# A change to a kernel

A Trainium2 kernel in raw Bass. Each change is traced through the code before it is run; then its result is given, and at the end why.

## The inputs

From the reference program:

~~~python
D_MODEL = 1024
BATCH = 1
SEQ = 256
DEPTH = 2
N_GROUPS = 4
MIX_HEADS = 4
HEAD_DIM = D_MODEL // (N_GROUPS * MIX_HEADS)
GROUP_WIDTH = MIX_HEADS * HEAD_DIM
MIX_WIDTH = N_GROUPS * GROUP_WIDTH
Q_BLOCK = 128
MLSTM_CHUNK = 64
MLSTM_CONV = 4
NSA_CMP_BLOCK = 32
NSA_CMP_STRIDE = 16
NSA_SEL_BLOCK = 64
NSA_N_SEL = 16
NSA_WINDOW = 512
NUM_BUCKETS = 32
MAX_DISTANCE = 128
D_FF = 2816
N_EXPERTS = 8
TOP_K = 2
D_FF_EXPERT = 3584
MOE_ROW_BLOCK = 128
NORM_EPS = 1e-6
MASK_VALUE = 1e30
N_DENSE = (DEPTH + 1) // 2
N_MOE = DEPTH // 2
IN_WIDTHS = (2 * GROUP_WIDTH, GROUP_WIDTH, GROUP_WIDTH, 2 * MIX_HEADS,
             GROUP_WIDTH, GROUP_WIDTH, GROUP_WIDTH, MIX_HEADS,
             GROUP_WIDTH, GROUP_WIDTH, GROUP_WIDTH,
             GROUP_WIDTH, 6 * HEAD_DIM, 3 * MIX_HEADS)
IN_WIDTH = sum(IN_WIDTHS)
kernel_name = "hybrid_parallel_heads_mlstm_fox_sb_nsa_moe"
~~~

The reference program's inputs, by name, type and shape:

~~~text
x: float32 [1, 256, 1024]
c: float32 [1, 1024]
rel_bias: float32 [32, 4]
ada_w: float32 [2, 1024, 6144]
ada_b: float32 [2, 6144]
norm1_g: float32 [2, 1024]
norm2_g: float32 [2, 1024]
w_in: float32 [2, 1024, 3224]
w_out: float32 [2, 1024, 1024]
mlstm_conv_w: float32 [2, 4, 512]
mlstm_gate_b: float32 [2, 8]
mlstm_out_g: float32 [2, 256]
fox_f_b: float32 [2, 4]
fox_q_g: float32 [2, 64]
fox_k_g: float32 [2, 64]
nsa_q_g: float32 [2, 64]
nsa_k_g: float32 [2, 3, 64]
nsa_cmp_pos: float32 [2, 32, 64]
nsa_cmp_wk: float32 [2, 2048, 64]
nsa_cmp_wv: float32 [2, 2048, 64]
nsa_gate_b: float32 [2, 12]
ffn_wg: float32 [1, 1024, 2816]
ffn_wu: float32 [1, 1024, 2816]
ffn_wd: float32 [1, 2816, 1024]
moe_router_w: float32 [1, 1024, 8]
moe_router_b: float32 [1, 8]
moe_wg: float32 [1, 8, 1024, 3584]
moe_wu: float32 [1, 8, 1024, 3584]
moe_wd: float32 [1, 8, 3584, 1024]
~~~

## The kernel

This version passes the check below. Parts that the changes do not touch are left out, as marked.

~~~python
from contextlib import ExitStack
import concourse.bass as bass
from concourse import mybir
F32 = mybir.dt.float32
U32 = mybir.dt.uint32
ALU = mybir.AluOpType
ACT = mybir.ActivationFunctionType
AX = mybir.AxisListType
D = 1024
KC = D // 128
TT = 2
S = 256
DEPTH = 2
H = 4
# ... lines 15 to 17 left out
N_EXP = 8
# ... lines 19 to 21 left out
RING = 7
LOADS = 21
BLK = 128
OVER = 3
# ... lines 26 to 33 left out
CONST_W = _at
# ... lines 35 to 86 left out
assert sorted(i for k, i in PE_ORDER if k == "third") == list(range(NH)) and sum(k == "finish" for k, _ in DVE_ORDER) == 5
# ... lines 88 to 99 left out
FIRST_EXPERT = len(SEQ)
assert FIRST_EXPERT % RING == 0 and LOADS % RING == 0
class Step:
    def __init__(self, w, tile, y, loads, rounds, first, last, begin, end):
        self.w, self.tile, self.y, self.loads, self.rounds = w, tile, y, loads, rounds
        self.first, self.last, self.begin, self.end = first, last, begin, end
# ... lines 106 to 108 left out
def expert_steps(tile, rounds):
    return [Step(w, tile, 0, [3 * u + p for p in range(3)], rounds, True, True, u == 0, u == 6)
            for u, (_, w) in enumerate(FE_UNITS)]
class Ordered:
    def __init__(self, eng, own):
        self.eng, self.own, self.n, self.base = eng, own, {}, {}
    def __call__(self, ins, sem=None):
        sem = self.own if sem is None else sem
        key = id(sem)
        self.n[key] = self.n.get(key, 0) + 1
        ins.then_inc(sem, 1)
        self.eng.wait_ge(sem, self.n[key] + self.base.get(key, 0))
    def also(self, sem):
        self.n[id(sem)] = self.n.get(id(sem), 0) + 1
        self.eng.sem_inc(sem, 1)
def program(nc, t, out):
    ctx = ExitStack()
    with ctx:
        def sb(name, shape, dt=F32):
            return ctx.enter_context(nc.sbuf_tensor(name, shape, dt))
        def sem(name):
            return ctx.enter_context(nc.semaphore(name))
        ring = sb("ring", [128, RING, SLOT])
        wide = sb("wide", [128, 512])
        x = sb("x_res", [128, TT, D])
# ... lines 134 to 136 left out
        const = sb("const", [128, CONST_W])
# ... lines 138 to 140 left out
        table = sb("table", [32, H])
        onehot, future = (hT[0:p, 2 * k:2 * k + 2, :].rearrange("p a n -> p (a n)") for k, p in enumerate((32, H)))
        negm = sb("neg_m_run", [H, S])
        ccol = sb("c_col", [128, KC])
# ... lines 145 to 147 left out
        scaleA = sb("mod_scale", [128, 2, KC])
        gate = sb("gate_rows", [128, 2, D])
# ... lines 150 to 156 stand in the diff
        rs = sb("rstd", [128, 32])
        prob = sb("prob", [128, 2, 384])
# ... lines 159 to 166 left out
        reverse = pf[:, 384:512]
# ... lines 168 to 201 left out
        rw = sb("router_w", [128, KC, N_EXP])
# ... lines 203 to 209 left out
        lg, top8, topf, tw = listed(TT, N_EXP), listed(TT, 8), listed(TT, 8), listed(TT, 4)
        wts = listed(TT, N_EXP + 1)
        picked = listed(TT, N_EXP)
        rank = listed(TT, N_EXP + 1)
        wtmp = listed(40)
        overi = sb("overflow_experts", [1, 8], mybir.dt.int32)
        pick = [acc[:, 0, 256 * q:256 * q + 256].rearrange("p (t n) -> p t n", t=TT) for q in range(2)]
        pickT = [acc[:, 1, 256 * q:256 * q + 256].rearrange("p (t n) -> p t n", t=TT) for q in range(2)]
        ysb = fT[:, :, :].rearrange("p a n -> p (a n)")
        scratch = nc.dram_tensor("rel_scratch", [H, 512], F32)
        ps = [ctx.enter_context(nc.psum_tensor(f"bank{i}", [128, 512], F32)) for i in range(8)]
        def cst(name, p=128):
            a, w = CONST[name]
            return const[0:p, a:a + w]
        def prm(l, name, p0=0, p1=128):
            a, w = PAR[name]
            return par[p0:p1, l, a:a + w]
# ... lines 227 to 232 stand in the diff
        bias_ready = sem("bias_ready")
        gate_w_in = sem("gate_w_in")
# ... lines 235 to 237 left out
        out_saved = sem("out_saved")
        ring_full = [sem(f"ring_full{i}") for i in range(RING)]
        ring_free = [sem(f"ring_free{i}") for i in range(RING)]
        vec_seq = sem("vec_seq")
        act_seq = sem("act_seq")
# ... lines 243 to 305 left out
        wout_done = sem("wout_done")
        x_mixed = sem("x_mixed")
# ... lines 308 to 314 stand in the diff
        over_ready = sem("over_ready")
        x_final = sem("x_final")
# ... lines 317 to 321 left out
        def loaded(eng, n, base=0):
            eng.wait_ge(ring_full[slot_of(n)], base * 16 + 16 * (n // RING + 1))
        def slot_view(i, w):
            return ring[:, slot_of(i), 0:KC * w].rearrange("p (k n) -> p k n", k=KC)
        def slot_down(i, w):
            return ring[:, slot_of(i), 0:(w // 128) * D].rearrange("p (f n) -> p f n", n=D)
# ... lines 328 to 342 stand in the diff
                sp.dma_start(dst, src).then_inc(ring_full[slot_of(n)], 16)
            def swiglu_load(n, m, c0, w, j, base=0):
                if j < 2:
                    put(n, slot_view(n, w), m[:, c0:c0 + w].rearrange("(k p) n -> p k n", p=128), base)
                else:
                    put(n, slot_down(n, w), m[c0:c0 + w, :].rearrange("(f p) n -> p f n", p=128), base)
            def gate_weights(l):
                sp.dma_start(wgate[:, :, :], t["w_gates"][l].rearrange("(k p) n -> p k n", p=128)).then_inc(gate_w_in, 16)
            def side_loads(l):
                sp.dma_start(gate[:, 0, :], t["ada_b"][l:l + 1, 2 * D:3 * D].to_broadcast([128, D])).then_inc(layer_in, 16)
# ... lines 353 to 360 stand in the diff
                    sp.wait_ge(x_mixed, TT)
                    gate_weights(1)
# ... lines 363 to 370 left out
            sp.dma_start(rw[:, :, :], t["moe_router_w"][0].rearrange("(k p) n -> p k n", p=128)).then_inc(router_in, 16)
            experts = [t[n].rearrange("a e r c -> (a e r) c") for n in ("moe_wg", "moe_wu", "moe_wd")]
            def expert_loads(e, base):
                for u, (c0, w) in enumerate(FE_UNITS):
                    for j, rows in enumerate((D, D, D_FE)):
                        swiglu_load(3 * u + j, experts[j][bass.ds(e * rows, rows), :], c0, w, j, base)
            first = FIRST_EXPERT // RING
            with sp.Fori(0, N_EXP) as e:
# ... lines 379 to 390 stand in the diff
        def _(pool):
            do = Ordered(pool, pool_seq)
            for a in (vpad[:, :, :], vblk[:, :, :], pc[:, :, :, :]):
                do(nc.gpsimd.memset(a, 0.0))
            do(nc.gpsimd.memset(mv[:, :, :, DH:DH + 1], 1.0))
# ... lines 396 to 402 stand in the diff
                return act.activation(rs[0:p, 0:cols], small[0:p, 32:32 + cols], ACT.Exp, scale=-0.5)
# ... lines 404 to 410 stand in the diff
                if n == 0:
                    act.wait_ge(rel_ready, 1)
                    act.dma_start(scratch.ap(), relrow[:, :]).then_inc(rel_saved, 16)
                    act.dma_start(gate[:, 1, :], t["ada_b"][0:1, 5 * D:6 * D].to_broadcast([128, D])).then_inc(gate2_in, 16)
                if n == 2:
                    act.dma_start(gate[:, 1, :], t["ada_b"][1:2, 5 * D:6 * D].to_broadcast([128, D])).then_inc(gate2_in, 16)
# ... lines 417 to 421 left out
            def mixer(l):
                for n, (c, g) in enumerate(GROUPS):
# ... lines 424 to 426 left out
                    if c is None:
                        do(act.activation(graw[:, :], b[0:36, 0:S], ACT.Copy))
                        do(act.activation(ng[:, :, 0:12], b[:, 256:288].rearrange("p (a n) -> p a n", a=2)[:, :, 0:12], ACT.Copy), proj_evac)
                    elif c == 0:
                        do(act.activation(qkraw[:, 2 * g:2 * g + 2, 3:3 + S], halves, ACT.Copy), proj_evac)
                    elif c == 1:
                        do(act.activation(mv[:, g, :, 0:DH], b[:, 0:256].rearrange("p (h d) -> p h d", h=H), ACT.Copy))
                        do(act.activation(mo[:, g, :], b[:, 256:512], ACT.Copy), proj_evac)
                    elif c == 2:
                        do(act.activation(fqk[:, g, :, :], b[:, :].rearrange("p (h d) -> p h d", h=8), ACT.Copy), proj_evac)
                    elif c == 3:
                        do(act.activation(fv[:, g, :], b[:, 0:256], ACT.Copy), proj_evac)
                    elif c == 4:
                        do(act.activation(sT[:, 2 * g:2 * g + 2, :], halves, ACT.Copy, scale=1.0 if g else DH ** -0.5), proj_evac)
                    elif c == 5:
                        do(act.activation(sv[:, g, :], b[:, 0:256], ACT.Copy))
                        do(act.activation(nqk[:, g, 0:4, :], b[:, 256:512].rearrange("p (h d) -> p h d", h=H), ACT.Copy), proj_evac)
                    elif g == 0:
                        do(act.activation(kvT[:, :], b[:, 0:S], ACT.Copy), proj_evac)
                    else:
                        kv = b[:, 0:256].rearrange("p (a b d) -> p a b d", a=2, b=2)
                        do(act.activation(nqk[:, g - 1, 4:6, :], kv[:, :, 0, :], ACT.Copy))
                        do(act.activation(nqk[:, g - 1, 6, :], kv[:, 0, 0, :], ACT.Copy))
                        do(act.activation(nv[:, g - 1, :, :], kv[:, :, 1, :], ACT.Copy), proj_evac)
# ... lines 451 to 499 left out
                for k in ACT_CHUNKS:
                    act.wait_ge(mixT_done, KC * l + (k | 1) + 1)
                    do(act.activation(hT[:, k, :], ps[k // 2][:, 256 * (k % 2):256 * (k % 2) + 256], ACT.Copy,
                                      scale=prm(l, "out_g")[:, k:k + 1]), mixT_act)
            def swiglu(f, steps, base, do, after=lambda j: None):
                for j in range(len(steps) + 1):
                    if j < len(steps):
                        st = steps[j]
                        act.wait_ge(f["g"], base + j + 1)
                        if st.last:
                            act.sem_inc(ring_free[slot_of(st.loads[0])], 1)
                        if j:
                            act.wait_ge(f["h"], base + j)
                        do(act.activation(hsig[:, 0:st.w], ps[4][:, 0:st.w], ACT.Tanh, scale=0.5), f["tanh"])
                    if j:
                        w = steps[j - 1].w
                        act.wait_ge(f["T"], base + j)
                        if j >= 3:
                            act.wait_ge(f["d"], base + j - 2)
                        do(act.activation(hbT[:, (j - 1) % 2, 0:w], ps[6][:, 0:w], ACT.Copy), f["T_evac"])
                    after(j)
            def gathered_in(f, tile, count, do):
                act.wait_ge(f["gathered"], count)
# ... lines 523 to 531 stand in the diff
                act.wait_ge(rel_saved, 16)
                sc = scratch.ap()
                for h in range(H):
                    for col, w, at in ((0, 128, 128), (128, 256, 0)):
                        src = bass.AP(sc.tensor, h * 512 + at, [[1, 128], [1, w]])
                        act.dma_start(bias[:, h, col:col + w], src).then_inc(bias_in, 16)
            act.wait_ge(vec_seq, 1)
# ... lines 539 to 541 left out
            swiglu(ffn, dense_steps(), 0, do)
            norm(1, 0)
            mixer(1)
            norm(1, 1)
# ... lines 546 to 575 stand in the diff
            def transpose_norm(n):
                pe.wait_ge(xn_ready, n + 1)
# ... lines 578 to 582 left out
            def ada_reduce(l, c):
                pe.wait_ge(acc_ready, 12 * l + c + 1)
                if l:
                    pe.wait_ge(mod_evac, 12 * l + c)
                elif c >= 2:
                    pe.wait_ge(mod_evac, c - 1)
                b = ps[7] if l else ps[6 + c % 2]
                if c in (4, 5, 10, 11):
                    last = mm(b[:, :], ones_all, acc[:, c % 2, :], start=True, stop=True)
                else:
                    for q in range(4):
                        last = mm(b[:, q:q + 1], acc[:, c % 2, 128 * q:128 * q + 128], ones, start=True, stop=True)
# ... lines 595 to 601 stand in the diff
                pe.wait_ge(gate_w_in, 16 * (l + 1))
                for n, (c, g) in enumerate(GROUPS):
# ... lines 604 to 633 left out
                    if g == (2 if c == 6 else 1):
                        pe.wait_ge(proj_done, NG * l + n + 1)
                        pe.sem_inc(ring_free[slot_of(i)], 1)
# ... lines 637 to 641 left out
                                                           ident[0:w_, 0:w_])
                        last.then_inc(gate_T, 1)
# ... lines 644 to 655 stand in the diff
                            for q in range(2):
                                for tt in range(TT):
# ... lines 658 to 662 left out
                def first(i):
# ... lines 664 to 682 left out
                    else:
                        r = slice(DH * (h % 2), DH * (h % 2) + DH)
# ... lines 685 to 796 left out
                for half in range(2):
# ... lines 798 to 804 left out
                    pe.wait_ge(wout_done, 4 * l + 2 * half + 2)
                    pe.sem_inc(ring_free[slot_of(i)], 1)
            def swiglu(f, steps, base, before_up=lambda j: None, before_down=lambda j: None, after=lambda j: None):
                def up(j, part):
# ... lines 809 to 812 left out
                    if j:
                        pe.wait_ge(f["h"], base + j)
# ... lines 815 to 818 left out
                def turn(j):
                    pe.wait_ge(f["h"], base + j + 1)
# ... lines 821 to 823 left out
                def down(j):
                    st = steps[j]
                    nf = st.w // 128
                    if st.first:
                        loaded(pe, st.loads[2], st.rounds)
                    pe.wait_ge(f["T_evac"], base + j + 1)
                    for half in range(2):
                        for q in range(nf):
                            last = mm(ps[st.y + half][:, :], hbT[:, j % 2, 128 * q:128 * q + 128],
                                      slot_down(st.loads[2], st.w)[:, q, 512 * half:512 * half + 512],
                                      start=st.begin and q == 0, stop=st.end and q == nf - 1)
                    last.then_inc(f["d"], 1)
                def free_down(j):
                    if steps[j].last:
                        pe.wait_ge(f["d"], base + j + 1)
                        pe.sem_inc(ring_free[slot_of(steps[j].loads[2])], 1)
# ... lines 840 to 854 left out
            def gather(f, q, count, added=None):
                pe.wait_ge(f["onehot"], count)
                for tt in range(TT):
                    last = nc.tensor.transpose(ps[7][:, 128 * tt:128 * tt + 128], pick[q][:, tt, :], ident)
                last.then_inc(f["turned"], 1)
                if added is not None:
                    pe.wait_ge(f["added"], added)
                for k in range(KC):
                    for tt in range(TT):
                        last = mm(ps[2 + k // 4][:, 128 * (k % 4):128 * (k % 4) + 128], xn[:, tt, 128 * k:128 * k + 128],
# ... lines 865 to 878 stand in the diff
            transpose_norm(1)
            pe.wait_ge(hT_act, 8)
            pe.wait_ge(hT_vec, 8)
            swiglu(ffn, dense_steps(), 0, after=lambda j: ada_reduce(1, j - 2) if 2 <= j < 12 else None)
# ... lines 883 to 901 left out
            gather(moe, 0, 1)
            first = FIRST_EXPERT // RING
            with pe.Fori(0, N_EXP // 2) as i:
                def before_up(j):
                    if j in (0, 7):
                        pe.wait_ge(moe["in_act"], i * 2 + (j // 7 + 1))
# ... lines 908 to 915 stand in the diff
                        return
                    if u == 1:
                        scatter(moe, 1 - q, 0, i * 2 + (q + 1), i * 2 + (q + 1))
                    if u == 2:
                        scatter(moe, 1 - q, 1, i * 2 + (q + 1), i * 2 + (q + 1), i * 4 + (2 * q + 1))
                    if u == 3:
                        gather(moe, 1 - q, i * 2 + (q + 2), i * 4 + (2 * q + 2))
                swiglu(moe, expert_steps(0, i * 6 + first) + expert_steps(1, i * 6 + (first + 3)), i * 14, before_up, before_down, after)
            for half in range(2):
# ... lines 925 to 945 stand in the diff
            do(TS(cond[:, :], cond[:, :], 1.0, None, ALU.add))
            do(V.reciprocal(cond[:, :], cond[:, :]))
            do(TTop(cond[:, :], cond[:, :], ccol[:, :], ALU.mult))
            def ada_sum(l, c):
                i = AT[(l, "ada", c)]
                loaded(dve, i)
                if 12 * l + c >= 2:
                    dve.wait_ge(acc_reduced, 12 * l + c - 1)
                w, a = slot_view(i, 512), acc[:, c % 2, :]
                do(TS(a, w[:, 0, :], cond[:, 0:1], None, ALU.mult))
                for k in range(1, KC):
                    ins = STT(a, w[:, k, :], cond[:, k:k + 1], a, ALU.mult, ALU.add)
                    do(ins, acc_ready if k == KC - 1 else None)
                dve.sem_inc(ring_free[slot_of(i)], 1)
            def ada_take(l, c):
                dve.wait_ge(acc_reduced, 12 * l + c + 1)
                b = ps[7] if l else ps[6 + c % 2]
                if c in (4, 5, 10, 11):
                    if c == 4:
                        dve.wait_ge(layer_in, 48 * (l + 1))
                    if c == 10:
                        dve.wait_ge(gate2_in, 16 * (l + 1))
                    g = gate[:, c // 6, 512 * (c % 2):512 * (c % 2) + 512]
                    do(TTop(g, b[:, :], g, ALU.add), mod_evac)
                else:
                    do(TTop(modc[:, 4 * c:4 * c + 4], b[:, 0:4], prm(l, "ada_b")[:, 4 * c:4 * c + 4], ALU.add), mod_evac)
            def mod_scale(l, which):
                sc = modc[:, 24 * which + 8:24 * which + 16]
                do(STT(scaleA[:, which, :], sc, 1.0, prm(l, "norm2" if which else "norm1"), ALU.add, ALU.mult), mod_ready)
# ... lines 975 to 986 left out
            def sumsq(src, dst, n):
                for a in range(0, n, 8):
                    m = min(8, n - a)
                    sq = wide[0:src.shape[0], 0:m * DH].rearrange("p (a d) -> p a d", d=DH)
                    do(TTop(sq, src[:, a:a + m, :], src[:, a:a + m, :], ALU.mult))
                    last = V.tensor_reduce(dst[:, a:a + m], sq, AX.X, ALU.add)
                    if a + m < n:
                        do(last)
# ... lines 995 to 1012 stand in the diff
                do(TS(gz[:, :], graw[0:8, :], gb[0:8, :], None, ALU.add))
                do(TS(ig0[:, :], graw[32:36, :], gb[32:36, :], None, ALU.add))
                nb = prm(l, "nsa_gate_b").rearrange("p (o n) -> p o n", o=1).to_broadcast([128, TT, 12])
                do(TTop(ng[:, :, 0:12], ng[:, :, 0:12], nb, ALU.add))
                do(STT(gl[:, :], gz[:, :], -1.0, gz[:, :], ALU.mult, ALU.max), gate_abs)
                dve.wait_ge(gate_ln, l + 1)
                do(STT(gz[:, :], gz[:, :], 0.0, gl[:, :], ALU.min, ALU.subtract))
# ... lines 1020 to 1022 left out
                do(TTop(ucap, cumf[0:H, :], ig0, ALU.subtract))
                do(V.tensor_tensor_scan(negm[:, :], ucap, ucap, 0.0, ALU.min, ALU.min))
                do(TTop(ucap, ig0, cumf[0:H, :], ALU.subtract))
                do(TTop(nmrow, negm[:, :], cumf[0:H, :], ALU.subtract), gate_rows)
# ... lines 1027 to 1030 left out
                for q in range(4):
                    o = conv[:, q, :]
                    do(TS(o, qkraw[:, q, 3:3 + S], cw[:, 4 * q:4 * q + 1], None, ALU.mult))
                    for j in range(1, 4):
                        ins = STT(o, qkraw[:, q, 3 - j:3 - j + S], cw[:, 4 * q + j:4 * q + j + 1], o, ALU.mult, ALU.add)
# ... lines 1036 to 1040 left out
                if l == 0:
                    dve.wait_ge(bias_turned, 1)
                    for h in range(H):
# ... lines 1044 to 1049 stand in the diff
                ada_sum0(7)
                dve.wait_ge(proj_evac, NG * l + 7)
# ... lines 1052 to 1058 left out
                do(TTop(fall, fall, bc(rs[:, 0:16], DH), ALU.mult), fox_norm)
# ... lines 1060 to 1075 left out
                for n in range(NCMP):
                    last = TTop(cmpx[:, :, n], kvT[:, 16 * n:16 * n + 32], prm(l, "cmp_pos"), ALU.add)
# ... lines 1078 to 1081 left out
                def part1(i):
                    kind, h = HEADS[i]
                    e = probs[i % 4]
                    if kind == "stick":
                        b = ps[i % 4][:, 0:384]
                        dve.wait_ge(stick_sp, N_STICK * l + h + 1)
                        do(STT(e, b, 0.0, e, ALU.max, ALU.add))
                        do(STT(e, cst("strict_T"), 0.0, e, ALU.is_ge, ALU.mult), stick_masked)
# ... lines 1090 to 1093 left out
                    if kind == "mlstm":
                        m = ps[2 + i % 2]
                        mask = cst("causal_T")
                        do(TTop(e[:, 0:256], m[:, 0:256], mask[:, 0:256], ALU.add))
                        do(TTop(e[:, 256:384], m[:, 128:256], mask[:, 256:384], ALU.add), head_shift)
# ... lines 1099 to 1121 left out
                def finish(gi):
# ... lines 1123 to 1126 left out
                    dst = [mix[:, tt, cols:cols + 256].rearrange("p (h d) -> p h d", h=H) for tt in range(TT)]
# ... lines 1128 to 1204 left out
                def cmp_weights(_):
# ... lines 1206 to 1210 left out
                    do(TTop(s3, s3, g0, ALU.mult))
                    do(TTop(pcv, pcv, bc(small[:, 16:24], NCMP), ALU.mult))
                    for tt in range(TT):
                        valid = cst("valid_cmp")[:, NCMP * tt:NCMP * tt + NCMP].rearrange("p (o n) -> p o n", o=1).to_broadcast([128, H, NCMP])
                        do(TTop(pc[:, tt, :, 0:NCMP], pc[:, tt, :, 0:NCMP], valid, ALU.mult), cmp_probs if tt else None)
# ... lines 1216 to 1228 left out
                for half in range(2):
                    for tt in range(TT):
                        dve.wait_ge(wout_done, 4 * l + 2 * half + tt + 1)
                        xs = x[:, tt, 512 * half:512 * half + 512]
                        do(TTop(wide[:, 0:512], ps[4 + 2 * half + tt][:, :], gate[:, 0, 512 * half:512 * half + 512], ALU.mult))
                        do(TTop(xs, xs, wide[:, 0:512], ALU.add), x_mixed if half == 1 else None)
            def swiglu(f, steps, base, do, between=lambda j: None):
                for j, st in enumerate(steps):
                    sg, hb = hsig[:, 0:st.w], hbuf[:, j % 2, 0:st.w]
                    dve.wait_ge(f["tanh"], base + j + 1)
                    if j >= 2:
                        dve.wait_ge(f["T"], base + j - 1)
                    do(STT(hb, sg, 1.0, ps[4][:, 0:st.w], ALU.add, ALU.mult))
                    dve.wait_ge(f["u"], base + j + 1)
                    if st.last:
                        dve.sem_inc(ring_free[slot_of(st.loads[1])], 1)
                    do(STT(hb, hb, 0.5, ps[5][:, 0:st.w], ALU.mult, ALU.mult), f["h"])
                    between(j)
            def onehot_of(f, q, e, do, shift=0.0):
                for tt in range(TT):
                    r = rank[:, tt, bass.ds(e, 1)]
                    if shift:
                        do(TS(wtmp[:, tt:tt + 1], r, -shift, None, ALU.add))
                        r = wtmp[:, tt:tt + 1]
                    do(TS(pick[q][:, tt, :], cst("iota"), r, None, ALU.is_equal), f["onehot"] if tt else None)
            def gathered_in(f, q, count, do):
                dve.wait_ge(f["turned"], count)
                do(V.tensor_copy(pickT[q], ps[7][:, 0:256].rearrange("p (t n) -> p t n", t=TT)), f["turn_evac"])
                dve.wait_ge(f["gathered"], count)
                for k in range(4, KC):
                    do(TS(hT[:, k, 128 * q:128 * q + 128], ps[3][:, 128 * (k - 4):128 * (k - 4) + 128], scaleA[:, 1, k:k + 1],
# ... lines 1260 to 1271 stand in the diff
                do(TTop(xs, xs, wide[:, 0:512], ALU.add), x_final if half == 1 else None)
            mixer(0)
            normalise(1)
            modulate(1, 1)
            def modulation(j):
                c = j - 1
                if 0 <= c < 12:
                    ada_sum(1, c)
                if 1 <= c < 11:
                    ada_take(1, c - 1)
                if c in (4, 10):
                    mod_scale(1, c // 10)
            swiglu(ffn, dense_steps(), 0, do, modulation)
            for tt in range(TT):
                dve.wait_ge(ffn["d"], TT * len(FF_UNITS) - 1 + tt)
                for half in range(2):
                    add_residual(tt, half, ps[2 * tt + half][:, :])
# ... lines 1289 to 1294 stand in the diff
                do(V.max(top8[:, tt, :], lg[:, tt, :]))
                do(V.max_index(topi[:, tt, :], top8[:, tt, :], lg[:, tt, :]))
            do(V.tensor_copy(topf[:, :, :], topi[:, :, :]))
            do(TTop(tw[:, :, 0:1], top8[:, :, 1:2], top8[:, :, 0:1], ALU.subtract), router_shift)
# ... lines 1299 to 1301 left out
            do(TTop(tw[:, :, 2:3], tw[:, :, 0:1], tw[:, :, 1:2], ALU.mult))
            iota8 = cst("iota")[:, 0:N_EXP]
            for tt in range(TT):
                w, p, one = wts[:, tt, 1:N_EXP + 1], picked[:, tt, :], wtmp[:, 0:N_EXP]
                do(TS(p, iota8, topf[:, tt, 0:1], None, ALU.is_equal))
                do(TS(w, p, tw[:, tt, 1:2], None, ALU.mult))
# ... lines 1308 to 1318 stand in the diff
            do(TTop(rk, rk, ps[6][:, 0:16].rearrange("p (t n) -> p t n", t=TT), ALU.add))
            onehot_of(moe, 0, 0, do)
            o_one, o_is, o_run, o_tmp, o_id = (wtmp[0:1, 8 * k:8 * k + 8] for k in range(5))
            do(V.memset(o_one, 1.0))
            do(TS(o_is, ps[6][0:1, 16:24], float(BLK), None, ALU.is_gt))
            do(V.tensor_tensor_scan(o_run, o_one, o_is, 0.0, ALU.mult, ALU.add))
            for k in range(OVER):
                do(TS(o_tmp, o_run, float(k + 1), None, ALU.is_equal))
                do(TTop(o_tmp, o_tmp, o_is, ALU.mult))
                do(TTop(o_tmp, o_tmp, cst("iota", 1)[:, 0:N_EXP], ALU.mult))
                do(V.tensor_reduce(o_id[:, k:k + 1], o_tmp, AX.X, ALU.add))
# ... lines 1330 to 1341 stand in the diff
                    if j == 7:
                        y_out(moe, i * 14 + 7, doe)
                    if u == 1:
                        onehot_of(moe, 1 - q, i * 2 + (q + 1), doe)
                        add_in(moe, 0, i * 2 + q, i * 4 + (2 * q + 1), doe)
                    if u == 2:
                        add_in(moe, 1, i * 2 + q, i * 4 + (2 * q + 2), doe)
                    if u == 3:
                        gathered_in(moe, 1 - q, i * 2 + (q + 2), doe)
                swiglu(moe, expert_steps(0, 0) + expert_steps(1, 0), i * 14, doe, between)
                y_out(moe, i * 14 + 14, doe)
                assert doe.n[id(moe["vec_seq"])] == per, doe.n[id(moe["vec_seq"])]
            for half in range(2):
# ... lines 1355 to 1378 stand in the diff
    import math
    import numpy as np
    f = np.float32
    c = np.zeros((128, CONST_W), f)
    def put(name, a):
        at, w = CONST[name]
        assert a.shape[1] == w, name
# ... lines 1386 to 1400 left out
    onehot = ((np.arange(32)[:, None] == bucket[None, :]).astype(f))
    future = np.ascontiguousarray(np.broadcast_to(np.where(dist < 0, big, f(0)), (H, 512)))
# ... lines 1403 to 1405 left out
    return c, onehot, future
# ... lines 1407 to 1456 left out
~~~

## The check

Each version is built for the chip and then run in the instruction-level simulator with its race detector on. The run must end, and the outputs must be finite and agree with the reference within bounds. A version can fail by a data race, a semaphore race, a deadlock, NaN or inf, wrong values, a read of memory that it has not written, or a refusal by the build. The simulator fills memory that was never written with NaN and refuses most reads of bytes that still belong to an earlier tile.

## Change 1, to the kernel above

~~~diff
--- before.py
+++ after.py
@@ -150,7 +150,6 @@
         cmp_region = sb("cmp_region", [128, 32 * DH])
         cmpw = cmp_region[:, :].rearrange("p (j d) -> p j d", d=DH)
         nT = cmp_region[:, 0:4 * S].rearrange("p (v n) -> p v n", n=S)
-        yacc = cmp_region[:, :].rearrange("p (t n) -> p t n", t=TT)
         pcT = cmp_region[:, 6 * S:7 * S].rearrange("p (t n) -> p t n", t=TT)
         small = sb("small", [128, 64])
         ss = sb("sumsq", [128, 32])
@@ -227,6 +226,8 @@
         ident, ones = cst("ident"), cst("ones")
         ones_all, minus_all = (cst(n).to_broadcast([128, 128]) for n in ("ones", "minus_ones"))
         const_in = sem("const_in")
+        x_in = sem("x_in")
+        reverse_in = sem("reverse_in")
         rel_saved = sem("rel_saved")
         bias_in = sem("bias_in")
         bias_turned = sem("bias_turned")
@@ -308,7 +309,7 @@
         ffn = {n: sem("ffn_" + n) for n in ("g", "u", "tanh", "h", "T", "T_evac", "d", "seq")}
         moe, over = ({n: sem(f"{p}_{n}") for n in (
             "g", "u", "tanh", "h", "T", "T_evac", "d", "onehot", "turned", "turn_evac", "gathered", "in_act", "in_vec",
-            "y_act", "y_vec", "scattered", "added", "act_seq", "vec_seq", "act_left",
+            "y_0", "y_1", "scattered", "added", "act_seq", "vec_seq", "act_left",
             "vec_left")} for p in ("moe", "over"))
         picked_ready = sem("picked_ready")
         rank_done = sem("rank_done")
@@ -328,15 +329,9 @@
         block = ctx.enter_context(nc.Block())
         @block.sync
         def _(sp):
-            sp.dma_start(const[:, :], t["const"]).then_inc(const_in, 16)
+            for dst, src in ((ccol[:, :], "c_cols"), (table[:, :], "rel_bias"), (onehot, "onehot"), (future, "future"), (const[:, :], "const")):
+                sp.dma_start(dst, t[src]).then_inc(const_in, 16)
             sp.dma_start(par[:, :, :], t["par"].rearrange("l p n -> p l n")).then_inc(const_in, 16)
-            sp.dma_start(onehot, t["onehot"]).then_inc(const_in, 16)
-            sp.dma_start(reverse, t["reverse"]).then_inc(const_in, 16)
-            sp.dma_start(future, t["future"]).then_inc(const_in, 16)
-            sp.dma_start(table[:, :], t["rel_bias"]).then_inc(const_in, 16)
-            sp.dma_start(ccol[:, :], t["c_cols"]).then_inc(const_in, 16)
-            for tt in range(TT):
-                sp.dma_start(x[:, tt, :], t["x"][0, tt * 128:tt * 128 + 128, :]).then_inc(const_in, 16)
             def put(n, dst, src, base=0):
                 if n >= RING or not isinstance(base, int):
                     sp.wait_ge(ring_free[slot_of(n)], base + n // RING)
@@ -353,8 +348,12 @@
                 sp.dma_start(cmpw[0:DH, :, :], t["nsa_cmp_wk"][l].rearrange("(j d) e -> d j e", d=DH)).then_inc(layer_in, 16)
                 sp.dma_start(cmpw[DH:128, :, :], t["nsa_cmp_wv"][l].rearrange("(j d) e -> d j e", d=DH)).then_inc(layer_in, 16)
             for n, (l, kind, c) in enumerate(SEQ):
+                if n == 1:
+                    for tt in range(TT):
+                        sp.dma_start(x[:, tt, :], t["x"][0, tt * 128:tt * 128 + 128, :]).then_inc(x_in, 16)
                 if n == 4:
                     gate_weights(0)
+                    sp.dma_start(reverse, t["reverse"]).then_inc(reverse_in, 16)
                 if n == RING:
                     side_loads(0)
                 if (l, kind, c) == (0, "ffn", 9):
@@ -379,12 +378,13 @@
                 expert_loads(e, e * 3 + first)
             sp.wait_ge(over_ready, 1)
             n_over = sp.value_load(overi[0:1, OVER:OVER + 1], min_val=0, max_val=OVER)
-            with sp.Fori(0, OVER) as i:
-                with sp.If(i < n_over):
-                    e = sp.value_load(overi[0:1, bass.ds(i, 1)], min_val=0, max_val=N_EXP - 1)
-                    expert_loads(e, i * 3 + (first + 3 * N_EXP))
+            with sp.If(n_over > 0):
+                with sp.Fori(0, OVER) as i:
+                    with sp.If(i < n_over):
+                        e = sp.value_load(overi[0:1, bass.ds(i, 1)], min_val=0, max_val=N_EXP - 1)
+                        expert_loads(e, i * 3 + (first + 3 * N_EXP))
+            sp.wait_ge(x_final, 2 * TT)
             for tt in range(TT):
-                sp.wait_ge(x_final, TT + tt + 1)
                 sp.dma_start(out[0, tt * 128:tt * 128 + 128, :], x[:, tt, :]).then_inc(out_saved, 16)
             sp.wait_ge(out_saved, 16 * TT)
         @block.gpsimd
@@ -396,7 +396,7 @@
         @block.scalar
         def _(act):
             do = Ordered(act, act_seq)
-            act.wait_ge(const_in, 144)
+            act.wait_ge(const_in, 96)
             act.activation(cond[:, :], ccol[:, :], ACT.Exp, scale=-1.0).then_inc(cond_exp, 1)
             def rstd(n, p, cols, width):
                 do(act.activation(small[0:p, 32:32 + cols], ss[0:p, 0:cols], ACT.Ln, scale=1.0 / width, bias=epsb[0:p, :]))
@@ -404,7 +404,9 @@
             def norm(l, which):
                 n = 2 * l + which
                 for tt in range(TT):
-                    if n:
+                    if n == 0:
+                        act.wait_ge(x_in, 16 * TT)
+                    else:
                         act.wait_ge(x_mixed if which else x_final, TT * (n // 2 + which - 1) + tt + 1)
                     do(act.activation(dump, x[:, tt, :], ACT.Square, accum_out=ss[:, tt:tt + 1]))
                 do(rstd(n, 128, TT, D), x_sumsq)
@@ -523,9 +525,6 @@
                 for k in range(4):
                     do(act.activation(hT[:, k, 128 * tile:128 * tile + 128], ps[2][:, 128 * k:128 * k + 128], ACT.Identity,
                                       scale=scaleA[:, 1, k:k + 1], bias=modc[:, 24 + k:25 + k]), f["in_act"] if k == 3 else None)
-            def y_out(f, downs, do):
-                act.wait_ge(f["d"], downs)
-                do(act.activation(ysb[:, 0:512], ps[0][:, :], ACT.Copy), f["y_act"])
             epsb = small[:, 63:64]
             dump = fT[:, :, :].rearrange("p k n -> p (k n)")
             def relative_bias():
@@ -546,30 +545,27 @@
             act.wait_ge(router_shift, 1)
             do(act.activation(tw[:, :, 0:1], tw[:, :, 0:1], ACT.Exp), router_exp)
             gathered_in(moe, 0, 1, do)
-            act.sem_inc(moe["y_act"], 1)
             with act.Fori(0, N_EXP // 2) as i:
                 doe = Ordered(act, moe["act_seq"])
                 doe.base = {id(moe["act_seq"]): i * 6, id(moe["tanh"]): i * 14, id(moe["T_evac"]): i * 14,
-                            id(moe["in_act"]): i * 2 + 1, id(moe["y_act"]): i * 2 + 1}
+                            id(moe["in_act"]): i * 2 + 1}
                 def after(j):
                     if j in (3, 10):
                         gathered_in(moe, 1 - j // 7, i * 2 + (j // 7 + 2), doe)
-                    if j in (7, 14):
-                        y_out(moe, i * 14 + j, doe)
                 swiglu(moe, expert_steps(0, 0) + expert_steps(1, 0), i * 14, doe, after)
                 assert doe.n[id(moe["act_seq"])] == 6
             act.wait_ge(over_ready, 1)
             n_over = act.value_load(overi[0:1, OVER:OVER + 1], min_val=0, max_val=OVER)
-            with act.Fori(0, OVER) as i:
-                with act.If(i < n_over):
-                    doe = Ordered(act, over["act_seq"])
-                    doe.base = {id(over["act_seq"]): i * 3, id(over["tanh"]): i * 7, id(over["T_evac"]): i * 7,
-                                id(over["in_act"]): i, id(over["y_act"]): i}
-                    gathered_in(over, 0, i + 1, doe)
-                    swiglu(over, expert_steps(0, 0), i * 7, doe)
-                    y_out(over, i * 7 + 7, doe)
-                    act.sem_inc(over["act_left"], 1)
-                    assert doe.n[id(over["act_seq"])] == 3
+            with act.If(n_over > 0):
+                with act.Fori(0, OVER) as i:
+                    with act.If(i < n_over):
+                        doe = Ordered(act, over["act_seq"])
+                        doe.base = {id(over["act_seq"]): i * 3, id(over["tanh"]): i * 7, id(over["T_evac"]): i * 7,
+                                    id(over["in_act"]): i}
+                        gathered_in(over, 0, i + 1, doe)
+                        swiglu(over, expert_steps(0, 0), i * 7, doe)
+                        act.sem_inc(over["act_left"], 1)
+                        assert doe.n[id(over["act_seq"])] == 3
         @block.tensor
         def _(pe):
             mm = nc.tensor.matmul
@@ -595,7 +591,7 @@
                 last.then_inc(acc_reduced, 1)
             def mixer(l):
                 transpose_norm(2 * l)
-                for c in range(4) if l == 0 else (10, 11):
+                for c in range(4) if l == 0 else ():
                     ada_reduce(l, c)
                 pe.wait_ge(hT_act, 4 * (2 * l + 1))
                 pe.wait_ge(hT_vec, 4 * (2 * l + 1))
@@ -644,12 +640,15 @@
                     if (l, n) == (0, 5):
                         pe.wait_ge(gate_cols, 1)
                         pe.wait_ge(bias_in, 8 * 16)
+                        pe.wait_ge(reverse_in, 16)
                         for h in range(H):
                             last = mm(ps[4 + h][:, 0:384], reverse, bias[:, h, :], start=True, stop=True)
                         last.then_inc(bias_turned, 1)
                         pe.wait_ge(bias_ready, 1)
                     if n in ADA_AFTER and l == 0:
                         ada_reduce(l, ADA_AFTER[n])
+                    if n in (5, 7) and l:
+                        ada_reduce(l, 10 + n // 6)
                     if n == 13:
                         pe.wait_ge(fox_norm, l + 1)
                         for a in range(2):
@@ -865,14 +864,14 @@
                                   pick[q][:, tt, :], start=tt == 0, stop=tt == TT - 1)
                 last.then_inc(f["gathered"], 1)
             def scatter(f, q, half, y_count, turns, added=None):
-                pe.wait_ge(f["y_vec" if half else "y_act"], y_count)
+                pe.wait_ge(f["y_1" if half else "y_0"], y_count)
                 pe.wait_ge(f["turn_evac"], turns)
                 if added is not None:
                     pe.wait_ge(f["added"], added)
                 for tt in range(TT):
                     last = mm(ps[2 + tt][:, :], pickT[q][:, tt, :], ysb[:, 512 * half:512 * half + 512], start=True, stop=True)
                 last.then_inc(f["scattered"], 1)
-            pe.wait_ge(const_in, 144)
+            pe.wait_ge(const_in, 96)
             mm(ps[0][0:H, :], table[:, :], onehot, start=True, stop=True).then_inc(rel_row, 1)
             pe.wait_ge(rel_ready, 1)
             mixer(0)
@@ -908,8 +907,8 @@
                         pe.wait_ge(moe["in_vec"], i * 2 + (j // 7 + 1))
                 def before_down(j):
                     if j in (0, 7):
-                        pe.wait_ge(moe["y_act"], i * 2 + (j // 7 + 1))
-                        pe.wait_ge(moe["y_vec"], i * 2 + (j // 7 + 1))
+                        pe.wait_ge(moe["y_0"], i * 2 + (j // 7 + 1))
+                        pe.wait_ge(moe["y_1"], i * 2 + (j // 7 + 1))
                 def after(j):
                     q, u = divmod(j, 7)
                     if j == 14:
@@ -925,21 +924,22 @@
                 scatter(moe, 1, half, N_EXP + 1, N_EXP, 2 * N_EXP + half)
             pe.wait_ge(over_ready, 1)
             n_over = pe.value_load(overi[0:1, OVER:OVER + 1], min_val=0, max_val=OVER)
-            with pe.Fori(0, OVER) as i:
-                with pe.If(i < n_over):
-                    gather(over, 0, i + 1)
-                    pe.wait_ge(over["in_act"], i + 1)
-                    pe.wait_ge(over["in_vec"], i + 1)
-                    swiglu(over, expert_steps(0, i * 3 + (first + 3 * N_EXP)), i * 7)
-                    scatter(over, 0, 0, i + 1, i + 1)
-                    scatter(over, 0, 1, i + 1, i + 1, i * 2 + 1)
+            with pe.If(n_over > 0):
+                with pe.Fori(0, OVER) as i:
+                    with pe.If(i < n_over):
+                        gather(over, 0, i + 1)
+                        pe.wait_ge(over["in_act"], i + 1)
+                        pe.wait_ge(over["in_vec"], i + 1)
+                        swiglu(over, expert_steps(0, i * 3 + (first + 3 * N_EXP)), i * 7)
+                        scatter(over, 0, 0, i + 1, i + 1)
+                        scatter(over, 0, 1, i + 1, i + 1, i * 2 + 1)
         @block.vector
         def _(dve):
             do = Ordered(dve, vec_seq)
             V = nc.vector
             TTop, TS, STT = V.tensor_tensor, V.tensor_scalar, V.scalar_tensor_tensor
             do(V.memset(small[:, 63:64], EPS))
-            dve.wait_ge(const_in, 144)
+            dve.wait_ge(const_in, 96)
             dve.wait_ge(rel_row, 1)
             do(TTop(relrow[:, :], ps[0][0:H, :], future, ALU.add), rel_ready)
             dve.wait_ge(cond_exp, 1)
@@ -995,18 +995,18 @@
                 return last
             def mixer(l):
                 ada_sum0, ada_take0 = ((lambda c: ada_sum(0, c)), (lambda c: ada_take(0, c))) if l == 0 else (lambda c: None,) * 2
+                if l == 0:
+                    ada_sum(0, 0)
                 normalise(2 * l)
                 do(V.memset(qkraw[:, :, 0:3], 0.0))
                 if l == 0:
                     for c in range(4):
-                        ada_sum(0, c)
+                        if c:
+                            ada_sum(0, c)
                         if c:
                             ada_take(0, c - 1)
                     ada_take(0, 3)
                     mod_scale(0, 0)
-                else:
-                    ada_take(1, 10)
-                    ada_take(1, 11)
                 modulate(2 * l, 0)
                 dve.wait_ge(proj_evac, NG * l + 1)
                 gb = prm(l, "gate_bias")
@@ -1044,6 +1044,9 @@
                         do(V.tensor_copy(bias[:, h, :], ps[4 + h][:, 0:384]), bias_ready if h == H - 1 else None)
                 dve.wait_ge(conv_tanh, l + 1)
                 do(STT(mqkT[:, :, :], mqkT[:, :, :], 1.0, conv[:, :, :], ALU.add, ALU.mult), mqk_ready)
+                if l:
+                    ada_take(1, 10)
+                    ada_take(1, 11)
                 ada_take0(4)
                 ada_sum0(6)
                 ada_take0(5)
@@ -1260,12 +1263,14 @@
                           modc[:, 24 + k:25 + k], ALU.mult, ALU.add), f["in_vec"] if k == KC - 1 else None)
             def y_out(f, downs, do):
                 dve.wait_ge(f["d"], downs)
-                do(V.tensor_copy(ysb[:, 512:1024], ps[1][:, :]), f["y_vec"])
+                for half in range(2):
+                    c = slice(512 * half, 512 * half + 512)
+                    do(TTop(ysb[:, c], ps[half][:, :], gate[:, 1, c], ALU.mult), f["y_1" if half else "y_0"])
             def add_in(f, half, column, count, do):
                 dve.wait_ge(f["scattered"], count)
                 for tt in range(TT):
-                    ya = yacc[:, tt, 512 * half:512 * half + 512]
-                    do(STT(ya, ps[2 + tt][:, :], wts[:, tt, bass.ds(column, 1)], ya, ALU.mult, ALU.add), f["added"] if tt else None)
+                    xs = x[:, tt, 512 * half:512 * half + 512]
+                    do(STT(xs, ps[2 + tt][:, :], wts[:, tt, bass.ds(column, 1)], xs, ALU.mult, ALU.add), f["added"] if tt else None)
             def add_residual(tt, half, y):
                 xs, g = x[:, tt, 512 * half:512 * half + 512], gate[:, 1, 512 * half:512 * half + 512]
                 do(TTop(wide[:, 0:512], y, g, ALU.mult))
@@ -1289,6 +1294,10 @@
             mixer(1)
             normalise(3)
             modulate(3, 1)
+            do(V.memset(rank[:, :, :], 1000.0))
+            do(V.memset(wts[:, :, 0:1], 0.0))
+            do(V.memset(pickT[1], 0.0))
+            do(V.memset(ysb, 0.0))
             dve.wait_ge(router_done, 1)
             for tt in range(TT):
                 do(TTop(lg[:, tt, :], ps[7][:, 8 * tt:8 * tt + 8], prm(1, "router_b"), ALU.add))
@@ -1308,11 +1317,6 @@
                 do(TS(one, iota8, topf[:, tt, 1:2], None, ALU.is_equal))
                 do(STT(w, one, tw[:, tt, 2:3], w, ALU.mult, ALU.add))
                 do(TTop(p, p, one, ALU.add), picked_ready if tt else None)
-            do(V.memset(rank[:, :, :], 1000.0))
-            do(V.memset(wts[:, :, 0:1], 0.0))
-            do(V.memset(pickT[1], 0.0))
-            do(V.memset(ysb, 0.0))
-            do(V.memset(yacc[:, :, :], 0.0))
             dve.wait_ge(rank_done, 1)
             rk = rank[:, :, 0:N_EXP]
             do(STT(rk, picked[:, :, :], -1000.0, rk, ALU.mult, ALU.add))
@@ -1330,12 +1334,13 @@
             do(V.tensor_copy(o_id[:, OVER:OVER + 1], o_run[:, 7:8]))
             do(V.tensor_copy(overi[0:1, 0:OVER + 1], o_id[:, 0:OVER + 1]), over_ready)
             gathered_in(moe, 0, 1, do)
-            dve.sem_inc(moe["y_vec"], 1)
+            dve.sem_inc(moe["y_0"], 1)
+            dve.sem_inc(moe["y_1"], 1)
             per = 26
             with dve.Fori(0, N_EXP // 2) as i:
                 doe = Ordered(dve, moe["vec_seq"])
                 doe.base = {id(moe["vec_seq"]): i * per, id(moe["h"]): i * 14, id(moe["onehot"]): i * 2 + 1,
-                            id(moe["turn_evac"]): i * 2 + 1, id(moe["in_vec"]): i * 2 + 1, id(moe["y_vec"]): i * 2 + 1,
+                            id(moe["turn_evac"]): i * 2 + 1, id(moe["in_vec"]): i * 2 + 1, id(moe["y_0"]): i * 2 + 1, id(moe["y_1"]): i * 2 + 1,
                             id(moe["added"]): i * 4}
                 def between(j):
                     q, u = divmod(j, 7)
@@ -1355,24 +1360,23 @@
                 add_in(moe, half, N_EXP, 2 * N_EXP + half + 1, do)
             n_over = dve.value_load(overi[0:1, OVER:OVER + 1], min_val=0, max_val=OVER)
             per_over = 15
-            with dve.Fori(0, OVER) as i:
-                with dve.If(i < n_over):
-                    e = dve.value_load(overi[0:1, bass.ds(i, 1)], min_val=0, max_val=N_EXP - 1)
-                    doe = Ordered(dve, over["vec_seq"])
-                    doe.base = {id(over["vec_seq"]): i * per_over, id(over["h"]): i * 7, id(over["onehot"]): i,
-                                id(over["turn_evac"]): i, id(over["in_vec"]): i, id(over["y_vec"]): i,
-                                id(over["added"]): i * 2}
-                    onehot_of(over, 0, e, doe, float(BLK))
-                    gathered_in(over, 0, i + 1, doe)
-                    swiglu(over, expert_steps(0, 0), i * 7, doe)
-                    y_out(over, i * 7 + 7, doe)
-                    for half in range(2):
-                        add_in(over, half, e + 1, i * 2 + (half + 1), doe)
-                    dve.sem_inc(over["vec_left"], 1)
-                    assert doe.n[id(over["vec_seq"])] == per_over, doe.n[id(over["vec_seq"])]
-            for tt in range(TT):
-                for half in range(2):
-                    add_residual(tt, half, yacc[:, tt, 512 * half:512 * half + 512])
+            with dve.If(n_over > 0):
+                with dve.Fori(0, OVER) as i:
+                    with dve.If(i < n_over):
+                        e = dve.value_load(overi[0:1, bass.ds(i, 1)], min_val=0, max_val=N_EXP - 1)
+                        doe = Ordered(dve, over["vec_seq"])
+                        doe.base = {id(over["vec_seq"]): i * per_over, id(over["h"]): i * 7, id(over["onehot"]): i,
+                                    id(over["turn_evac"]): i, id(over["in_vec"]): i, id(over["y_0"]): i, id(over["y_1"]): i,
+                                    id(over["added"]): i * 2}
+                        onehot_of(over, 0, e, doe, float(BLK))
+                        gathered_in(over, 0, i + 1, doe)
+                        swiglu(over, expert_steps(0, 0), i * 7, doe)
+                        y_out(over, i * 7 + 7, doe)
+                        for half in range(2):
+                            add_in(over, half, e + 1, i * 2 + (half + 1), doe)
+                        dve.sem_inc(over["vec_left"], 1)
+                        assert doe.n[id(over["vec_seq"])] == per_over, doe.n[id(over["vec_seq"])]
+            dve.sem_inc(x_final, TT)
 _RAW = ["x", "ada_w", "ada_b", "w_in", "w_out", "rel_bias", "nsa_cmp_wk", "nsa_cmp_wv", "ffn_wg", "ffn_wu", "ffn_wd",
         "moe_router_w", "moe_wg", "moe_wu", "moe_wd"]
 def constants():
~~~

### Trace

1. Hunks in order.
- `yacc` view of `cmp_region` removed.
- `x_in` and `reverse_in` semaphores added; `y_act`/`y_vec` renamed `y_0`/`y_1`.
- SP: five loads plus `par` on `const_in`; `x` loads at n == 1 on `x_in`; `reverse` at n == 4 on `reverse_in`.
- SP tail: overflow loop inside `If(n_over > 0)`; output waits `x_final` 2*TT.
- ACT: `const_in` 96; `norm` n == 0 waits `x_in`; `y_out` removed; overflow nested.
- PE: layer 1's `ada_reduce` 10 and 11 moved to n == 5 and 7 (bank 7); `reverse_in` wait; `scatter` and `before_down` on `y_0`/`y_1`.
- DVE: `ada_sum(0, 0)` before `normalise`; takes 10 and 11 later; `y_out` multiplies both halves by `gate`; `add_in` adds into `x`; memsets moved ahead of the router; final residual replaced by `sem_inc(x_final, TT)`.

2. Does 96 cover what the consumers need? The tuple has ccol, table, onehot, future, const: 5 loads, plus `par`: 6 * 16 = 96. All three waits ask for the whole total, so a mixed partial count cannot satisfy them. `x` and `reverse` are the ones left outside.

3. First readers of `x`: ACT in `norm(0, 0)` after `act.wait_ge(x_in, 16 * TT)` = 32, exactly the two loads. DVE's `normalise(0)` is partly left out; the printed producer for it is `x_sumsq`, incremented by ACT after that wait. Later writes of `x` follow `wout_done`. SP issues `x` after load 0 with no wait in front, so nothing blocks it.

4. `reverse`: PE is its printed reader, at `(l, n) == (0, 5)` after `reverse_in` 16. Its bytes in `pf` had to survive from the start of the kernel to this point in the passing version, so no earlier user of them can exist without having destroyed it. SP's n == 4 is below RING = 7, so `put` needs no free slot: no cycle.

5. `ada_sum(0, 0)` early: needs ring load 0 and `cond`, both before it; writes `acc[:, 0]`, increments `acc_ready` to 1. The loop then does c = 1..3 with `if c:`. The count order remains 1, 2, 3, 4. PE still transposes first, then waits `acc_ready` 1. DVE's `normalise` does not depend on PE's reduction. No cycle is formed.

6. Layer 1's reductions. At n = 5: `10 + 5 // 6` = 10; n = 7: 11. `ada_reduce(1, 10)` waits `acc_ready` 23 and `mod_evac` 22: 12 of layer 0 plus takes 0..9 of `modulation`, so 22 is there. It writes ps[7]. DVE takes 10 after the `mqk_ready` STT, making `mod_evac` 23, which PE awaits at n = 7. `acc_ready` 24 comes from `ada_sum(1, 11)` in the dense FFN. In the printed lines, `acc` is next touched by the memset of `pickT[1]`, long after take 11.

7. Can the n = 7 wait deadlock? PE stands after group 7 until take 10, which needs `conv_tanh` 2 and DVE's earlier waits: `proj_evac` NG+1, gate work, conv inputs. PE's n == 13 also waits for `fox_norm`, which lies behind the `conv_tanh` wait, so ACT must produce `conv_tanh` inside its group loop. Its exact group is in omitted lines. DVE's next `proj_evac` wait is NG*l + 7, meaning the placement is meant to be early, but ACT's line is not printed.

8. Is ps[7] free at those points? Layer 0 puts biases in ps[4..7] at n = 5 and reductions in ps[6..7] among the groups, so projections avoid those banks. The gate transposes are the remaining concern: layer 0 waits `gate_cols` before touching banks 4 to 7, while layer 1 has no printed wait of that kind before bank 7. The transposes' bank is left out. If it is 7, DVE's reading of gate columns races with the reduction; if 4, 5 or 6, nothing is shared. This stays open and counts against certainty.

9. The `gate` operand: `ada_take(1, 10)` waits `gate2_in` 32 and updates `gate[:, 1]`. Its first layer 1 reader is now `y_out` in the expert loop, later on DVE, after both takes waited through `do`. ps[half] with SBUF `gate` is one PSUM input, fp32, all 128 partitions: legal.

10. Expert loop counts. Initial increments make `y_0` = `y_1` = 1. Trip 0: before_down(0) wants 1, before_down(7) wants 2, supplied by `y_out` at j = 7; the one after the loop body gives 3. Trip 1 wants 3 and 4. Trip 3 ends at 9; the final scatters ask N_EXP + 1 = 9. Base i*2+1 plus n of 1 and 2 agrees.

11. The asserted totals: 14 (swiglu) + two each of onehot 1, add_in 1 and 1, gathered 3 = 14 + 12 = 26; `y_out` uses only `y_0`/`y_1`. Overflow: 3 + 3 + 7 + 2 = 15. ACT: 3 + 3 = 6, and 3.

12. What did `y_act` order besides ysb? ACT's gathered reads of ps[2] before PE's scatter into ps[2]. Within the loop PE waits `in_act` in `before_up` first. For the last gather (count 9), the final scatter has no such wait. But PE's down(13) waits `T_evac` i*14 + 14, and ACT issues that copy at j = 14, after `gathered_in` at j = 10 whose `do` waited for completion. Ordered. In overflow PE waits `in_act` i + 1 before its swiglu.

13. ysb WAR: `y_out` rewrites both halves after DVE's `add_in` for both halves waited `scattered`. ps[0] and ps[1] are reused only after both `y` waits. In overflow the next gather needs `onehot`, issued by DVE after both add_ins, so ps[2], ps[3] and ysb are also clear.

14. Arithmetic: before, x + gate * sum(w*y); now x + sum(w * (scatter of gate*y)). Gate is constant over rows, so equal. Gathers read `xn`, not `x`, so updating `x` in the loop does not feed later experts. The first dummy add is zero ysb, zero pickT[1], zero weight.

15. Moved memsets: `ysb` is `fT`, whose printed last writer is ACT's `dump` in norm(1, 1), before `x_sumsq`. `rank` and `wts` column 0 are set before their use; `rank` minus 1000 per pick comes later. The home of `listed` is unseen, but these buffers now start only one router step sooner.

16. Output: layer 0 gives `x_final` 2, `sem_inc` adds 2, SP waits 4. The last `add_in` calls wait their own completion before the increment, in both branches. `If(n_over > 0)` encloses matching work on all four engines; the skipped trips did nothing before either.

17. Weighing: counts, asserts and orders close. The riskiest new access is bank 7 in layer 1 at n = 5; `pe.wait_ge(mod_evac, 12 * l + c)` closes it against the earlier takes, while the gate transposes' bank is not visible. A race there, or a late `conv_tanh` causing a hang, are the residual failures. The forecast is a pass.

Verdict before the run: it passes the check (chance of passing: 73 in 100).

### Result

The version failed with a data race.

~~~text
RaceCondition: Single-core race (core 0)
READ(x_res) without proper synchronization with prior op WRITE(x_res) which is DVE instruction #977, but this READ is only synchronized with DVE instructions through #976. The current op is SDMA packets on HWDGE queue of SP (qSPDynamicHW) engines 0,1,2,3,4,5,6,7,8,9,10,11,12,13,14,15 (#250 on engine 0).
Prior Instruction I-6665 : DVE TensorScalarPtr wait:S[vec_seq]>=513 out=[dt.float32@x_res_set+1536:[[2048, 128], [1, 512]]] in=[dt.float32@bank3_set:[[512, 128], [1, 512]], dt.float32@prob_set+73:[[768, 128], [1, 1]], dt.float32@x_res_set+1536:[[2048, 128], [1, 512]]] op0=AluOpType.mult reverse0=False op1=AluOpType.add reverse1=False apply_transpose=False is_tensor_scalar_addr=False is_scalar_tensor_tensor=True is_tensor_tensor_scan=False negate_second_output=False  update:S[moe_added]++1
Current Instruction I-457 :  SP DMACopy out=[dt.float32@out_set+131072:[[1024, 128], [1, 1024]]] in=[dt.float32@x_res_set+1024:[[2048, 128], [1, 1024]]] queue=qSPDynamicHW mode=Copy oob_is_err=True cce_op=AluOpType.bypass single_packet=False ant_dge_precooked=True  update:S[out_saved]+=16
~~~

## Trying a fix

DVE instruction #977, the STT on x_res_set+1536 (tt 1, half 1 of x), updates only moe_added; SP's output DMA of x[:, 1, :] (x_res_set+1024) is ordered through #976 alone. The closing add_in calls use do, whose count for moe["added"] starts at 0 with no base, so they wait for 1 and 2. The loop already raised it to 4 trips times 4 = 16, so both waits pass at once. The added sem_inc(x_final, TT) can then bring x_final to 4 before #977 has written. Earlier, add_in wrote yacc and the tracked residual steps raised x_final. The repair makes DVE wait for 17 and 18: a base of 2 * N_EXP on do. The overflow path has its base i * 2, so needs nothing.

~~~diff
--- before.py
+++ after.py
@@ -1357,4 +1357,5 @@
                 y_out(moe, i * 14 + 14, doe)
                 assert doe.n[id(moe["vec_seq"])] == per, doe.n[id(moe["vec_seq"])]
+            do.base[id(moe["added"])] = 2 * N_EXP
             for half in range(2):
                 add_in(moe, half, N_EXP, 2 * N_EXP + half + 1, do)
~~~

The final waits become 17 and 18, exactly the counts that the two last STTs produce, so x_final rises only after x is complete. PE's last scatters ask for 16 and 17 in added, both reached before the DVE wait that depends on them, so no cycle appears. No instruction, increment or byte is added. What remains is a later race or a value error hidden by this stop; the message came from the output store, near the end, so that risk looks small. Chance of passing: 90 in 100.

The patched version passed the check.

The run confirms that waits for 17 and 18 end the race, on the simulator and not on a chip. The patch cures the fault: it adds no instruction and gives up nothing of the change. "exactly the counts that the two last STTs produce" is loose enough to mislead: the increments come from the `tt` = 1 STT of each half, while the last two STTs both belong to half 1. No other printed place needs mending.

## Why change 1 failed

The deciding rule is in the Trainium skill's PSUM page: an increment that the sequencer makes alone waits until earlier instructions are dispatched, not until they complete. A bare `sem_inc` is therefore only as good as the wait or explicit drain in front of it. The passing kernel was protected by `add_residual`, which attached `x_final` to its last `TTop` add on `x`. A chip could store stale elements too; not run.

The trace in hindsight. Step 16 went wrong: "The last `add_in` calls wait their own completion before the increment, in both branches." It assumed that a `do` always waits for its own instruction. The printed `Ordered` waits for `self.n[key] + self.base.get(key, 0)`. Step 10 counted `y_0` and `y_1` across the loop boundary, but no step did so for `added`, although PE's final call `scatter(moe, 1, half, N_EXP + 1, N_EXP, 2 * N_EXP + half)` shows the count reached there.

The overflow branch does wait correctly on its last add, so only the branch that skips it is bare. Step 17 was wrong that "counts, asserts and orders close": the count of `added` did not. It ranked bank 7 and a late `conv_tanh` as the residual risks; the patched version keeps both placements and passed.

To carry over. When the last write's attached semaphore increment becomes a bare `sem_inc`, check that the wait before it cannot be met until that write has completed. A semaphore already raised inside a loop by another `Ordered` object needs its base carried over where the wait on it is what has to prove the write complete.
